# A change to a kernel

A Trainium2 kernel in raw Bass. Each change is traced through the code before it is run; then its result is given, and at the end why.

## The inputs

From the reference program:

~~~python
D_MODEL = 1024
BATCH = 1
SEQ = 256
DEPTH = 2
CHUNK = 64
N_META = 16
N_EVEN = (DEPTH + 1) // 2
N_ODD = DEPTH // 2
EPS = 1e-6
D_FF = 4 * D_MODEL
HG_HEADS = 4
HG_K = 128
HG_V = (D_MODEL // 2) // HG_HEADS
HG_KW = HG_HEADS * HG_K
HG_VW = HG_HEADS * HG_V
MLA_HEADS = 4
NOPE = 128
ROPE = 64
V_DIM = (D_MODEL // 2) // MLA_HEADS
QK_DIM = NOPE + ROPE
Q_RANK = 256
KV_RANK = 256
ROPE_THETA = 10000.0
Q_BLOCK = 128
IN_SPLITS = (HG_KW, 2 * HG_KW, 2 * HG_KW + HG_VW, 2 * HG_KW + 2 * HG_VW,
             2 * HG_KW + 2 * HG_VW + Q_RANK, 2 * HG_KW + 2 * HG_VW + Q_RANK + KV_RANK)
IN_COLS = 2 * HG_KW + 2 * HG_VW + Q_RANK + KV_RANK + ROPE
POOL_WINDOWS = (2, 4, 8, 16)
POOL_GROUPS = len(POOL_WINDOWS)
POOL_G = D_MODEL // POOL_GROUPS
N_A_LAYERS = DEPTH // 2
N_B_LAYERS = DEPTH - N_A_LAYERS
CONV_WIDTH = 3
N_HEADS = 8
HEAD_DIM = D_MODEL // (2 * N_HEADS)
V_HEAD_DIM = 2 * HEAD_DIM
QK_WIDTH = N_HEADS * 2 * HEAD_DIM
V_WIDTH = N_HEADS * V_HEAD_DIM
PLE_DIM = 256
def setup_inputs(seed=0):
    out = dict(first_inputs(seed))
    for name, value in second_inputs(seed + 1).items():
        if name != "x":
            out[name + "_2"] = value
    return out
def setup_inputs(seed=0):
    import zlib
    import numpy as np
    out = dict(_drawn_inputs(seed))
    spreads = {}
    factors = {'mlp_norm': 8.31,
     'hgrn_out_norm': 33.159,
     'mla_q_a_norm': 8.0,
     'mla_kv_a_norm': 8.0,
     'q_norm': 8.0,
     'k_norm': 8.0,
     'g_pre_ple_2': 41.216,
     'g_subln_2': 171.904,
     'pool_scale': 18.729,
     'g_pre_mix_2': 6.242,
     'g_post_mix_2': 36.174,
     'g_pre_ffn_2': 17.832,
     'g_post_ffn_2': 38.2,
     'g_post_ple_2': 38.679,
     'g_kv_2': 8.0,
     'rel_bias_2': 7.839,
     'diff_lambda_2': 4.13}
    for name, (base, spread) in spreads.items():
        noise = np.random.default_rng([zlib.crc32(name.encode()), seed]).standard_normal(out[name].shape)
        drawn = base * np.exp(spread * noise) if base else spread * noise
        out[name] = __import__('jax').numpy.asarray(drawn.astype(out[name].dtype))
    for name, factor in factors.items():
        out[name] = (out[name] * factor).astype(out[name].dtype)
    return out
~~~

## The kernel

This version passes the check below. Parts that the changes do not touch are left out, as marked.

~~~python
import math
from contextlib import ExitStack
import numpy as np
import concourse.bass as bass
from concourse import mybir
T = 272
NM = 16
S = 256
UW = 1024
NR = 4
NH = 7
FF2 = 2816
TILES = ((0, 16), (16, 144), (144, 272))
def weight_units():
# ... lines 15 to 40 left out
    for layer in range(2):
        proj("up", "w_mlp_up", layer, 0, 4096)
        for g in range(4):
            for kcs in blocks(32):
                if layer == 0 and g and kcs[0] == 16:
                    u.append(("pool", "pool_w", (0, g - 1), [0, 1], cols(0, 256)))
                for c in (256 * g, 256 * g + 128):
                    u.append(("down", "w_mlp_down", layer, kcs, cols(c, c + 128)))
        if layer == 0:
            u.append(("pool", "pool_w", (0, 3), [0, 1], cols(0, 256)))
    for layer in range(2):
# ... lines 52 to 70 left out
        for g in range(4):
            for kcs in blocks(22):
                for c in (256 * g, 256 * g + 128):
                    u.append(("fdown", "w_ffn_down_2", layer, kcs, cols(c, c + 128)))
# ... lines 75 to 89 left out
NG = _at
# ... lines 91 to 150 left out
        def then_inc(self, sem, by):
            return self
    INS = Ins()
    def activation(self, *a, **k):
        return Dry.INS
    tensor_tensor = tensor_scalar = scalar_tensor_tensor = tensor_copy = copy_predicated = activation
    tensor_tensor_scan = tensor_reduce = tensor_tensor_reduce = reciprocal = memset = matmul = transpose = dma_start = activation
    def wait_ge(self, sem, value):
        return None
# ... lines 160 to 164 left out
    def mark(self, engine, kind, idx, by):
        if kind not in self.sems:
            self.sems[kind] = self.make(kind)
        assert self.owner.setdefault(kind, engine) == engine, (kind, engine)
        self.count[kind] = self.count.get(kind, 0) + by
        key, now = (kind, *idx), (kind, self.count[kind])
        assert self.value.get(key, now) == now, key
        self.value[key] = now
        return self.sems[kind], by
    def also(self, event, same):
        self.value[event] = self.value[same]
class Engine:
    def __init__(self, name, e, sig):
        self.name, self.e, self.sig, self.seen, self.free, self.units = name, e, sig, {}, {}, 0
        self.dry = isinstance(e, Dry)
    def wait_ge(self, kind, *idx):
        if self.dry:
            return
        by, value = self.sig.value[(kind, *idx)]
        if self.seen.get(by, 0) < value:
            self.seen[by] = value
            self.e.wait_ge(self.sig.sems[by], value)
    def mark(self, kind, *idx):
        return self.sig.mark(self.name, kind, idx, 1)
    def mark_dma(self, kind, *idx):
        return self.sig.mark(self.name, kind, idx, 16)
# ... lines 191 to 218 left out
def program(nc, xin, pin, gains, cst, wpack, out):
    f32, f32r, u32 = mybir.dt.float32, mybir.dt.float32r, mybir.dt.uint32
    ALU, ACT, AX = mybir.AluOpType, mybir.ActivationFunctionType, mybir.AxisListType
    units = weight_units()
    offs, at = [], 0
    for un in units:
# ... lines 225 to 227 left out
    for n, un in enumerate(units):
        unit_at[un[0], sum(1 for m in units[:n] if m[0] == un[0])] = n
    NU = len(units)
    scratch = nc.dram_tensor("bias_rows", (8, 384), f32)
    ctx = ExitStack()
    with ctx:
# ... lines 234 to 237 left out
        X = sb("X", [128, 8, T])
        RAW = [sb(f"RAW{i}", [128, UW]) for i in range(NR)]
        WH = [sb(f"WH{i}", [128, UW], f32r) for i in range(NH)]
        WL = [sb(f"WL{i}", [128, UW], f32r) for i in range(NH)]
        G = sb("G", [128, NG])
# ... lines 243 to 261 left out
                    for buf in (UH, UL))
        PS = ctx.enter_context(nc.psum_tensor("PS", [128, 8, 512], f32))
        def g(name, j=0, p=128):
            return G[0:p, GAT[name] + j:GAT[name] + j + 1]
        def both(r):
            return r.unsqueeze(1).to_broadcast([128, 2, r.shape[1]])
        def X_(j, a=NM, b=T):
            return X[:, j, a:b]
        def load_unit(s, n):
            w = width(units[n])
            src = wpack[offs[n]:offs[n] + 128 * w].rearrange("(p n) -> p n", p=128)
            if n >= NR:
                s.wait_ge("wl", n - NR)
            s.e.dma_start(RAW[n % NR][:, 0:w], src).then_inc(*s.mark_dma(f"raw{n % NR}", n))
        def act_split(a, upto):
            while a.units < min(NU, upto):
                n, a.units = a.units, a.units + 1
                w = width(units[n])
                a.wait_ge(f"raw{n % NR}", n)
                if n >= NH:
                    a.wait_ge("used", n - NH)
                a.e.activation(WH[n % NH][:, 0:w], RAW[n % NR][:, 0:w], ACT.Copy).then_inc(*a.mark("wh", n))
        def dve_split(v, upto):
            while v.units < min(NU, upto):
                n, v.units = v.units, v.units + 1
                w = width(units[n])
                v.wait_ge("wh", n)
                v.e.tensor_tensor(WL[n % NH][:, 0:w], RAW[n % NR][:, 0:w], WH[n % NH][:, 0:w].bitcast(f32),
                                  ALU.subtract).then_inc(*v.mark("wl", n))
# ... lines 291 to 298 stand in the diff
                if short and not i:
                    t.e.matmul(o[:, 0:short], part(n, 1, kw, a, b), xh(kx)[:, 0:short], start=True, stop=True)
                for p, (hw, x) in enumerate(((1, xh), (1, xl), (0, xh))):
                    ins = t.e.matmul(o, part(n, hw, kw, a, b), x(kx), start=first and not i and not p,
                                     stop=last and i == len(kcs) - 1 and p == 2)
            return ins
        def products_rows(t, o, kcs, w, xh, xl, ready, between=None):
            ins = None
            for i, (n, kw, kx) in enumerate(kcs):
                t.wait_ge("wl", n)
                t.wait_ge(*ready(kx))
                for p, (x, hw) in enumerate(((xh, 1), (xl, 1), (xh, 0))):
                    ins = t.e.matmul(o, x(kx), part(n, hw, kw, 0, w), start=not i and not p,
                                     stop=i == len(kcs) - 1 and p == 2)
                if between is not None and i < len(kcs) - 1:
                    between(i)
            return ins
        pairs = [(k, k) for k in range(8)]
        def halves_of(n):
            return [(n + k // 4, k % 4, k) for k in range(8)]
        def keep_going(t, n, st=None, done=None):
            if done is not None:
                b = banks.at[done]
            else:
                b = banks.take(t, ("ones",), None) if st is None else banks.at["root", st] + 1
            if st is not None:
                t.wait_ge("rs", st)
            for _ in range(n):
                t.e.matmul(PS[:, b, 0:256], ONER[:, :], ONER[:, :].unsqueeze(1).to_broadcast([128, 2, 128]), start=True,
                           stop=True)
        def first_products(t, bs, xh, xl, ready, w):
            for _, n in bs:
                t.wait_ge("wl", n)
            for k in range(8):
                t.wait_ge(*ready(k))
                for x, (b, n) in enumerate(bs):
                    for p, (hw, x_) in enumerate(((1, xh), (1, xl), (0, xh))):
# ... lines 336 to 403 left out
            b = banks.at["root", st]
            a.wait_ge("sum", st)
            if w == T:
                a.e.activation(rooted(st, 0, NM), PS[0:NM, b, 1:2], ACT.Sqrt, bias=EPS[0:NM, 0:1], scale=1.0 / 1024)
            a.e.activation(rooted(st, 1, 128, 2), PS[:, b:b + 2, 0], ACT.Sqrt, bias=EPS[:, 0:1], scale=1.0 / 1024).then_inc(
                *a.mark("rs", st))
        def root_recip(v, st, w):
            v.wait_ge("rs", st)
            if w == T:
                v.e.reciprocal(rooted(st, 0, NM), rooted(st, 0, NM))
            v.e.reciprocal(rooted(st, 1, 128, 2), rooted(st, 1, 128, 2)).then_inc(*v.mark("rr", st))
        def root_spread(t, st, w):
            b = banks.at["root", st]
            t.wait_ge("rr", st)
            t.wait_ge("id")
            for x, (a, z) in token_blocks(w):
                ins = t.e.matmul(PS[:, b, a:z], rooted(st, x).to_broadcast([128, 128]), ID[:, 0:z - a], start=True, stop=True)
            ins.then_inc(*t.mark("rsp", st))
        def spread(st, w):
            return PS[:, banks.at["root", st], 0:w]
        def root_keep(a, st, i, w):
            a.wait_ge("rsp", st)
            a.e.activation(RR[i][:, 0:w], spread(st, w), ACT.Copy).then_inc(*a.mark("rk", st))
        def preload(a, func):
            a.wait_ge("ones", 1)
            a.e.activation(SM[:, 60:61], EPS[:, 0:1], func)
        def split_hi(a, key, hi, src, gc):
            a.e.activation(hi, src, ACT.Copy, scale=gc).then_inc(*a.mark("uh", *key))
        def split_lo(v, key, lo, src, gc, hi):
# ... lines 433 to 443 stand in the diff
            load_unit(s, 3)
        def gpsimd_start(p):
            p.e.memset(ONE[:, :], 1.0).then_inc(*p.mark("ones", 0))
            p.e.memset(EPS[:, :], 1e-6).then_inc(*p.mark("ones", 1))
            p.e.memset(RS[:, :], 1.0).then_inc(*p.mark("ones", 2))
        sc = ExitStack()
        C = sb("C", [128, NCA - 128], scope=sc)
        def c(name, a=0, b=None, p=128, p0=0):
            w = dict(CST)[name]
            at = CAT[name] - 128
            return C[p0:p, at + a:at + (w if b is None else b)]
        CO = sb("CO", [128, 64], scope=sc)
        Q, HG, LF, K, B, E, QB, KB = (sb(n, [128, 4, T], scope=sc) for n in ("Q", "HG", "LF", "K", "B", "E", "QB", "KB"))
        VT = sb("VT", [128, 3, 512], scope=sc)
        ATT = sb("ATT", [128, 8, 128], scope=sc)
        ATM = sb("ATM", [16, 4, 16], scope=sc)
        KT = sb("KT", [128, 3, 512], scope=sc)
        QN, KN = sb("QN", [128, 4, T], scope=sc), sb("KN", [128, 4, T], scope=sc)
        CQ = sb("CQ", [128, 4, T], scope=sc)
        CH = sb("CH", [128, 4, T], f32r, scope=sc)
        CL = sb("CL", [128, 4, T], f32r, scope=sc)
        KR = sb("KR", [64, 1, T], scope=sc)
        QR = sb("QR", [64, 4, T], scope=sc)
        VM = sb("VM", [128, 3, 512], scope=sc)
        STT = sb("STAT", [128, 3, 16], scope=sc)
        EL = sb("EL", [128, 4, 5], scope=sc)
        PM = sb("PM", [16, 4, 16], scope=sc)
        KRR, RT = CQ[0:64, :, :], TMA[0:64, :, :]
        RKV, OUTA, QE, KD = ACC[1][:, 0, :], K, Q, K
# ... lines 473 to 496 left out
                return [(v[:, :, 0:h], v[:, :, h:2 * h], v[:, :, h - 1:h])]
            return [(z[:, x, 16:T].rearrange("p (n s) -> p n s", s=2 * h)[:, :, 0:h],
                     z[:, x, 16:T].rearrange("p (n s) -> p n s", s=2 * h)[:, :, h:2 * h],
                     z[:, x, 16:T].rearrange("p (n s) -> p n s", s=2 * h)[:, :, h - 1:h]) for x in range(4)]
        def gpsimd_mixer(p):
            for i, (z, val) in enumerate(((QB[:, :, :], 0.0), (KB[:, :, :], 0.0), (ATT[:, :, :], 0.0), (ATM[:, :, :], 0.0),
                                          (E[:, :, :], 1.0))):
                p.e.memset(z, val).then_inc(*p.mark("zero", i))
            p.wait_ge("zero", 4)
            p.e.memset(E[:, :, 0:1], 0.0).then_inc(*p.mark("zero", 5))
            p.wait_ge("zero", 5)
            p.e.memset(E[:, :, 16:T:64], 0.0).then_inc(*p.mark("zero", 6))
            p.wait_ge("scan")
            for i in range(2, 6):
                h, ee = LEVELS[i], EB[i % 2]
                p.wait_ge("op", i - 2)
                for (bl, br, ref), (el, er, _) in zip(halves(B, h), halves(ee, h)):
                    rb = ref.to_broadcast(list(bl.shape))
                    p.e.tensor_tensor(el, rb, bl, ALU.subtract)
                    ins = p.e.tensor_tensor(er, br, rb, ALU.subtract)
                ins.then_inc(*p.mark("exg", i))
        def tensor_mixer(t):
            u_ready = (lambda k: ("ul", "m", k))
            def project(key, js, freed):
                for j in js:
                    n = unit_at[key, j]
                    z = len(units[n][4])
                    b = banks.take(t, (key, j), (freed, key, j))
                    products(t, PS[0:z, b, 0:T], n, pairs, 0, z, xh_full, xl_full, u_ready).then_inc(*t.mark("mix", key, j))
# ... lines 526 to 534 stand in the diff
                sig.also(("used", unit_at["hf", 0]), ("mix", "hf", 0))
                keep_going(t, 6, done=("ones",))
            def tile_with_root():
                n = unit_at["hf", 2]
                b = banks.take(t, ("hf", 2), ("ev", "hf", 2))
                products(t, PS[:, b, 0:T], n, pairs[0:4], 0, 128, xh_full, xl_full, u_ready, True, False)
                root_spread(t, "m", T)
                products(t, PS[:, b, 0:T], n, pairs[4:8], 0, 128, xh_full, xl_full, u_ready, False, True).then_inc(
                    *t.mark("mix", "hf", 2))
                sig.also(("used", n), ("mix", "hf", 2))
            def values(uu, i, between=None):
                n = unit_at["hi", 2 * uu]
                a, z = TILES[i]
                b = banks.take(t, ("hi", uu, i), ("vt", uu, i))
                products_rows(t, PS[0:z - a, b, 0:256], halves_of(n), 256, lambda k: UH[:, k, a:z],
                              lambda k: UL[:, k, a:z], u_ready, between).then_inc(*t.mark("mix", "hi", uu, i))
                if i == 2:
                    for x in range(2):
                        sig.also(("used", n + x), ("mix", "hi", uu, 2))
            def keys_turned():
                for i, (a, z) in enumerate(TILES):
                    t.wait_ge("kdec")
                    b = banks.take(t, ("kt", i), ("kt", i))
                    for hh in range(4):
                        ins = t.e.transpose(PS[0:z - a, b, 128 * hh:128 * hh + 128], KD[:, hh, a:z], ID[:, :])
                    ins.then_inc(*t.mark("mix", "kt", i))
            def intra(level, kb, qb):
                b = banks.take(t, ("att", level), ("att", level), 2)
                for hh in range(4):
# ... lines 564 to 601 left out
            def up(key, x, ks, m, freed):
                n = unit_at[key, x]
                b = banks.take(t, (key, x), freed, 4)
                for h in range(4):
                    ins = products(t, PS[0:m, b + h, 0:T], n, ks, m * h, m * h + m, lambda k: CH[:, k, :],
# ... lines 607 to 645 left out
            def gate_tile(x):
# ... lines 647 to 649 left out
                ins = products(t, PS[:, banks.at["hg", 3], 0:T], n, [(k, k) for k in ks], 0, 128, xh_full, xl_full, u_ready,
# ... lines 651 to 771 left out
            def wout(j, ks):
# ... lines 773 to 778 left out
                ins = products(t, PS[:, banks.at["wout", j], 0:T], n, [(k, k) for k in ks], 0, 128, xh_full, xl_full,
# ... lines 780 to 800 left out
        def scalar_mixer(a):
# ... lines 802 to 806 left out
            def values(uu, i):
                m = TILES[i][1] - TILES[i][0]
                a.wait_ge("mix", "hi", uu, i)
                a.wait_ge("rr", "m")
                a.e.activation(VT[0:m, i, 256 * uu:256 * uu + 256], PS[0:m, banks.at["hi", uu, i], 0:256], ACT.Copy,
                               scale=rooted("m", i, m)).then_inc(*a.mark("vt", uu, i))
            def latent(x, m):
                key = ("cq", "ckv")[x]
                src = PS[:, banks.at[key, m], 0:T]
                a.wait_ge("mix", key, m)
                a.e.activation(LSQ[:, 2 * x + m, :], src, ACT.Square).then_inc(*a.mark("lsq", 2 * x + m))
                a.e.activation(CH[:, 2 * x + m, :], src, ACT.Copy, scale=g(("qa", "kva")[x], m)).then_inc(
                    *a.mark("ch", 2 * x + m))
            def queries():
                b0 = banks.at["qup", 0]
                a.wait_ge("mix", "qup", 0)
                a.e.activation(QN[:, :, :], PS[:, b0:b0 + 4, 0:T], ACT.Copy).then_inc(*a.mark("qn"))
                a.wait_ge("scan")
                a.wait_ge("qn")
                a.e.activation(QSQ[:, :, :], QN[:, :, :], ACT.Square).then_inc(*a.mark("hsq", "q", 0))
            def query_rest():
                b1 = banks.at["qup", 1]
                a.wait_ge("mix", "qup", 1)
                a.e.activation(QR[:, :, :], PS[0:64, b1:b1 + 4, 0:T], ACT.Copy, scale=g("qr", 0, 64)).then_inc(*a.mark("qn", 1))
                a.e.activation(QRSQ[:, :, :], PS[0:64, b1:b1 + 4, 0:T], ACT.Square).then_inc(*a.mark("hsq", "q", 1))
            def value_rows():
                for i, (p0, z) in enumerate(TILES):
                    m = z - p0
                    a.wait_ge("mix", "vup", i)
# ... lines 836 to 847 stand in the diff
                    act_split(a, 2)
            for p in range(4):
                square(a, "m", 0, p, X[:, 2 * p:2 * p + 2, :], T)
            act_split(a, 4)
            a.wait_ge("ones", 2)
            root_sqrt(a, "m", T)
            root_keep(a, "m", 0, T)
            a.wait_ge("g")
            a.wait_ge("lb", 0)
            a.e.activation(E1, LO, ACT.Exp).then_inc(*a.mark("lba", 0))
            act_split(a, 9)
            a.wait_ge("ev", "hf", 3)
            a.e.activation(B[:, :, :], LF[:, :, :], ACT.Abs).then_inc(*a.mark("fgate", 0))
            a.wait_ge("fgate", 0)
            a.e.activation(B[:, :, :], B[:, :, :], ACT.Exp, scale=-1.0).then_inc(*a.mark("fgate", 1))
            a.wait_ge("lb", 4)
            a.e.activation(LOM, OM, ACT.Ln).then_inc(*a.mark("lba", 1))
            a.wait_ge("fgate", 1)
            a.e.activation(B[:, :, :], B[:, :, :], ACT.Ln, bias=1.0).then_inc(*a.mark("fgate", 2))
            act_split(a, 10)
            a.wait_ge("k1")
            a.e.activation(K[:, :, :], K[:, :, :], ACT.Exp, scale=-1.0).then_inc(*a.mark("fgate", 3))
            act_split(a, 12)
            a.wait_ge("lfmax")
            a.e.activation(B[:, :, :], B[:, :, :], ACT.Exp, scale=-1.0).then_inc(*a.mark("fgate", 4))
            a.wait_ge("fgate", 4)
            for h in range(4):
                a.e.activation(B[:, h, :], B[:, h, :], ACT.Ln, scale=LO[:, h:h + 1], bias=1.0).then_inc(
# ... lines 876 to 903 left out
            a.e.activation(RKV, PS[:, banks.at["hr", "l"], 0:T], ACT.Copy).then_inc(*a.mark("rkv"))
# ... lines 905 to 921 left out
            for i, (p0, z) in enumerate(TILES):
                a.wait_ge("mix", "kt", i)
                a.e.activation(KT[0:z - p0, i, :], PS[0:z - p0, banks.at["kt", i], :], ACT.Copy).then_inc(*a.mark("kt", i))
# ... lines 925 to 958 left out
            a.e.activation(UH[:, 0:4, :], OUTA[:, :, :], ACT.Copy).then_inc(*a.mark("uh", "o", 3))
            value_rows()
            def turn(hh):
# ... lines 962 to 964 left out
                a.e.activation(PT0[hh % 2], PS[0:16, banks.at["pt0", hh], 0:T], ACT.Copy).then_inc(*a.mark("pt0", hh))
# ... lines 966 to 978 left out
        def vector_mixer(v):
# ... lines 980 to 983 left out
            def exponents(i):
                h, ee = LEVELS[i], EB[i % 2]
                v.wait_ge("scan")
                for (bl, br, ref), (el, er, _) in zip(halves(B, h), halves(ee, h)):
                    rb = ref.to_broadcast(list(bl.shape))
                    v.e.tensor_tensor(el, rb, bl, ALU.subtract)
                    ins = v.e.tensor_tensor(er, br, rb, ALU.subtract)
# ... lines 991 to 1036 left out
            def latent(x, m):
                v.wait_ge("ch", 2 * x + m)
                v.e.scalar_tensor_tensor(out=CL[:, 2 * x + m, :], in0=PS[:, banks.at[("cq", "ckv")[x], m], 0:T],
                                         scalar=g(("qa", "kva")[x], m), in1=CH[:, 2 * x + m, :].bitcast(f32),
                                         op0=ALU.mult, op1=ALU.subtract).then_inc(*v.mark("cl", 2 * x + m))
# ... lines 1042 to 1096 left out
                    return
                v.wait_ge("st", ch - 1)
                v.wait_ge("el")
                for hh in range(4):
                    cs = slice(128 * hh, 128 * hh + 128)
                    ins = v.e.scalar_tensor_tensor(out=STS[ch][:, cs], in0=STS[ch - 1][:, cs], scalar=EL[:, hh, ch:ch + 1],
                                                   in1=PS[:, b, cs], op0=ALU.mult, op1=ALU.add)
                ins.then_inc(*v.mark("st", ch))
            def rotated(key, rr, nh):
                b = banks.at["rot", key]
                cb = c("cos", p=64).unsqueeze(1).to_broadcast([64, nh, T])
                sb_ = c("sin", p=64).unsqueeze(1).to_broadcast([64, nh, T])
                v.wait_ge("c")
                v.wait_ge(*(("qn", 1) if key == "q" else ("gr", key)))
                v.wait_ge("mix", "rot", key)
                v.e.tensor_tensor(rr, rr, cb, ALU.mult).then_inc(*v.mark("rcos", key))
                v.wait_ge(*(("hsum", "q") if key == "q" else ("rsum", "q")))
                v.e.tensor_tensor(RT[:, 0:nh, :], PS[0:64, b:b + nh, 0:T], sb_, ALU.mult).then_inc(*v.mark("rsin", key))
                v.wait_ge("rsin", key)
                v.wait_ge("rcos", key)
                v.e.tensor_tensor(rr, rr, RT[:, 0:nh, :], ALU.add).then_inc(*v.mark("rsum", key))
            def normed():
                b = banks.at["hr", "k"]
                v.wait_ge("mix", "hr", "k")
                v.wait_ge("gk")
                v.e.scalar_tensor_tensor(out=KN[:, :, :], in0=KN[:, :, :], scalar=GK, in1=PS[:, b:b + 4, 0:T],
                                         op0=ALU.mult, op1=ALU.mult)
                v.wait_ge("rsum", "k")
# ... lines 1125 to 1133 stand in the diff
            for p in range(4):
                add_squares(v, "m", 0, p, T)
            dve_split(v, 4)
            root_recip(v, "m", T)
            v.wait_ge("g")
            lbg = G[:, GAT["lb"]:GAT["lb"] + 4]
            v.e.tensor_tensor(LO, lbg, lbg, ALU.subtract).then_inc(*v.mark("lb", 0))
            v.wait_ge("rr", "m")
            r3 = rooted("m", 0, 128, 3)
            v.e.tensor_tensor(R2, r3, r3, ALU.mult).then_inc(*v.mark("r2"))
            v.e.tensor_tensor(GK, g("qn"), g("kn"), ALU.mult).then_inc(*v.mark("gk"))
            for h in range(4):
                dve_split(v, h + 5)
                divided("hf", h, LF)
            v.wait_ge("lba", 0)
            v.e.reciprocal(OM, E1).then_inc(*v.mark("lb", 1))
            v.wait_ge("lb", 1)
            v.e.tensor_tensor(LBv, E1, OM, ALU.mult).then_inc(*v.mark("lb", 2))
            v.wait_ge("lb", 2)
            v.e.tensor_tensor(LO, LBv, LBv, ALU.subtract).then_inc(*v.mark("lb", 3))
            v.wait_ge("lb", 3)
            v.e.tensor_scalar(OM, LO, -1.0, 1.0, ALU.mult, ALU.add).then_inc(*v.mark("lb", 4))
            dve_split(v, 9)
            divided("hq", 0, Q)
            divided("hq", 1, Q)
            v.wait_ge("fgate", 2)
            v.e.scalar_tensor_tensor(out=K[:, :, :], in0=LF[:, :, :], scalar=0.0, in1=B[:, :, :], op0=ALU.max,
                                     op1=ALU.add).then_inc(*v.mark("k1"))
            v.e.scalar_tensor_tensor(out=LF[:, :, :], in0=LF[:, :, :], scalar=0.0, in1=B[:, :, :], op0=ALU.min,
                                     op1=ALU.subtract).then_inc(*v.mark("lf", 0))
# ... lines 1164 to 1207 left out
            v.e.tensor_tensor(E[:, :, 0:16], B[:, :, 15:16].to_broadcast([128, 4, 16]), B[:, :, 0:16], ALU.subtract)
            for hh in range(4):
                v4 = (lambda z: z[:, hh, 16:T].rearrange("p (n s) -> p n s", s=64))
                ins = v.e.tensor_tensor(v4(E), v4(B)[:, :, 63:64].to_broadcast([128, 4, 64]), v4(B), ALU.subtract)
# ... lines 1212 to 1255 left out
            def scores(i):
# ... lines 1257 to 1259 left out
                if i == 0:
# ... lines 1261 to 1264 left out
                    v.e.tensor_reduce(mx, P[:, :, :], AX.X, ALU.max).then_inc(*v.mark("mx0", i))
                    v.wait_ge("mx0", i)
                    v.e.tensor_tensor(P[:, :, :], P[:, :, :], mx.unsqueeze(2).to_broadcast([16, 4, 16]), ALU.subtract).then_inc(
# ... lines 1268 to 1279 left out
            def probabilities(i):
                _, P, _, sm = block(i)
                v.wait_ge("pexp", i)
                if i == 0:
                    v.e.tensor_reduce(sm, P[:, :, :], AX.X, ALU.add).then_inc(*v.mark("sm0"))
# ... lines 1285 to 1302 left out
            v.e.tensor_tensor(UL[:, 0:4, :], OUTA[:, :, :], UH[:, 0:4, :].bitcast(f32), ALU.subtract).then_inc(
# ... lines 1304 to 1310 left out
            def attend(hh):
                v.wait_ge("uh", "o", 4 + hh)
                v.e.tensor_tensor(UL[:, 4 + hh, :], PS[:, banks.at["at", hh], 0:T], UH[:, 4 + hh, :].bitcast(f32),
                                  ALU.subtract).then_inc(*v.mark("ul", "o", 4 + hh))
# ... lines 1315 to 1322 left out
            for j in range(8):
# ... lines 1324 to 1327 left out
                v.e.tensor_tensor(X[:, j, :], X[:, j, :], PS[:, banks.at["wout", j], 0:T], ALU.add).then_inc(
# ... lines 1329 to 1348 left out
        def tensor_mlp(t, layer):
            st, w = f"mlp{layer}", T - TOK0[layer]
            xh, xl = (lambda k: mlp_input(layer, k)[0]), (lambda k: mlp_input(layer, k)[1])
# ... lines 1352 to 1354 left out
            first_products(t, bs, xh, xl, u_ready, w).then_inc(*t.mark("up", layer, 3))
# ... lines 1356 to 1358 left out
            for f in range(32):
                if f > 3:
                    b = banks.take(t, ("up", layer, f), ("relu", layer, f))
                    products(t, PS[:, b, 0:w], n0 + f, pairs, 0, 128, xh, xl, u_ready).then_inc(*t.mark("up", layer, f))
# ... lines 1363 to 1366 left out
            for gg in range(4):
                bs = [banks.take(t, ("down", layer, 2 * gg + m), ("res", st, 2 * gg + m)) for m in range(2)]
                for k0 in range(0, 32, 8):
                    for m in range(2):
                        n = unit_at["down", 32 * layer + 8 * gg + k0 // 4 + m]
                        products(t, PS[:, bs[m], 0:w], n, [(k, k0 + k) for k in range(8)], 0, 128, hh, hl,
# ... lines 1373 to 1376 left out
        def scalar_mlp(a, layer):
            st, w = f"mlp{layer}", T - TOK0[layer]
            for p in range(4):
# ... lines 1380 to 1385 left out
                square(a, st, 1, p, X[:, 2 * p:2 * p + 2, TOK0[layer]:T], w)
            n0 = unit_at["up", 32 * layer]
            act_split(a, n0 + NH)
            def steps(f):
# ... lines 1390 to 1393 left out
                a.e.activation(HH[layer][:, f, 0:w], tb, ACT.Copy).then_inc(*a.mark("hh", layer, f))
# ... lines 1395 to 1402 left out
            for i in range(32):
                act_split(a, unit_at["down", 32 * layer + i] + NH)
                if layer == 0:
                    gg = i // 8 - 1
                    if i == 4:
                        a.wait_ge("hl", 0, 31)
                        a.e.dma_start(BWF, cst[:, CAT["bw"]:CAT["bw"] + 1024]).then_inc(*a.mark_dma("bwf", 0))
                        a.e.dma_start(BW0F, cst[:, CAT["bw0"]:NC1]).then_inc(*a.mark_dma("bwf", 1))
                    if i == 7:
                        a.wait_ge("bwf", 1)
                        a.e.activation(BW[:, :], BWF, ACT.Copy)
                        a.e.activation(BW0[:, :], BW0F, ACT.Copy).then_inc(*a.mark("bw"))
                    if gg >= 0 and i % 8 == 1:
                        scalar_split_pool(a, (2 * gg, 2 * gg + 1))
                        square(a, "pool", 0, gg, X[:, 2 * gg:2 * gg + 2, :], T)
# ... lines 1418 to 1425 left out
        def vector_mlp(v, layer):
# ... lines 1427 to 1443 left out
            def low(f):
                v.wait_ge("hh", layer, f)
                v.e.tensor_tensor(HL[layer][:, f, 0:w], TB[layer][f % 8][:, 0:w], HH[layer][:, f, 0:w].bitcast(f32),
                                  ALU.subtract).then_inc(*v.mark("hl", layer, f))
# ... lines 1448 to 1513 left out
        def scalar_split_pool(a, js):
            for j in js:
                a.wait_ge("res", "mlp0", j)
                split_hi(a, ("pool", j), UH[:, j, :], X[:, j, :], g("mix1", j))
        def scalar_group(a, g_):
# ... lines 1519 to 1521 left out
            a.e.activation(VF[:, :, 256 * g_:256 * g_ + 256], src, ACT.Copy)
            a.e.activation(VF0[:, 256 * g_:256 * g_ + 256], PS[0:16, banks.at["pv0", g_], 0:256], ACT.Copy).then_inc(
# ... lines 1524 to 1533 left out
        def scalar_pool(a):
            a.wait_ge("acc", "pool", 1)
            a.free["sq", 1] = ("sum", "pool")
            for m in range(2):
                a.wait_ge("res", "mlp0", 6 + m)
                a.e.activation(SQ[1][:, m, :], X[:, 6 + m, :], ACT.Square).then_inc(*a.mark("sq", "pool", 3, m))
                scalar_split_pool(a, [6 + m])
            root_sqrt(a, "pool", T)
            def high(g0, g1):
# ... lines 1543 to 1547 left out
                for i, src, vh, _ in pool_parts(g0, g1):
                    a.e.activation(vh, src, ACT.Copy, scale=rooted("pool", i, 128 if i else 16)).then_inc(*a.mark("vh", g0, i))
# ... lines 1550 to 1552 left out
        def vector_split_pool(v, js):
            for j in js:
                split_lo(v, ("pool", j), UL[:, j, :], X[:, j, :], g("mix1", j), UH[:, j, :])
        def vector_pool(v):
# ... lines 1557 to 1559 left out
            def low(g0, g1):
                for i, src, vh, vl in pool_parts(g0, g1):
                    v.wait_ge("vh", g0, i if g0 < 3 or i == 0 else 2)
                    ins = v.e.scalar_tensor_tensor(out=vl, in0=src, scalar=rooted("pool", i, 128 if i else 16),
                                                   in1=vh.bitcast(f32), op0=ALU.mult, op1=ALU.subtract)
# ... lines 1565 to 1590 left out
        def tensor_output(t, key, st, freed, hh, hl, ready, blocks=((0, 8),), first=0):
            for gg in range(first, 4):
                bs = [banks.take(t, (st, 2 * gg + m), ("m", st, 2 * gg + m)) for m in range(2)]
                for bi, (k0, kn) in enumerate(blocks):
                    for m in range(2):
                        n = OUT_UNIT[st] + 2 * (len(blocks) * gg + bi) + m
                        products(t, PS[:, bs[m], 0:S], n, [(k, k0 + k) for k in range(kn)], 0, 128, hh, hl,
                                 ready, bi == 0, bi == len(blocks) - 1,
# ... lines 1599 to 1603 left out
        def scalar_output(a, name, st, nb=1):
            for gg in range(4):
# ... lines 1606 to 1608 left out
                for m in range(2):
# ... lines 1610 to 1622 left out
                    a.e.activation(M[:, j, :], src, ACT.Copy, scale=g(name, j)).then_inc(*a.mark("m", st, j))
# ... lines 1624 to 1643 left out
        def enter_scalar(a, st, prev, gain, fill):
            root_sqrt(a, prev, S)
            for p in range(4):
                fill(p)
                for j in (2 * p, 2 * p + 1):
                    a.wait_ge("x2", st, j)
                    split_hi(a, (st, j), UHS[:, j, 0:S], X_(j), g(gain, j))
                square(a, st, 0, p, X[:, 2 * p:2 * p + 2, NM:T], S)
        def add_normed(v, st, prev, j, n):
            ms, xs = XM[prev][:, j:j + n, :], X[:, j:j + n, NM:T]
# ... lines 1654 to 1661 left out
        def enter_vector(v, st, prev, gain, split=0, ahead=0):
            root_recip(v, prev, S)
            dve_split(v, split)
            for p in range(4):
# ... lines 1666 to 1670 left out
                for j in (2 * p, 2 * p + 1):
                    split_lo(v, (st, j), ULS[:, j, 0:S], X_(j), g(gain, j), UHS[:, j, 0:S])
# ... lines 1673 to 1681 left out
        def tensor_conv(t):
            u_ready = (lambda k: ("ul", "sc", k))
            n0 = unit_at["sc", 0]
            for gg in range(4):
                for part_ in range(3):
# ... lines 1687 to 1694 left out
                    elif gg or part_ == 2:
                        for m in range(2):
                            b = banks.take(t, ("sc", gg, part_, m), (("cp", "cpm", "cym")[part_], 2 * gg + m))
                            products(t, PS[:, b, 0:S], n + m, pairs, 0, 128, uh, ul, u_ready).then_inc(
# ... lines 1699 to 1704 left out
        def scalar_conv(a):
            for p in range(4):
                if p == 3:
                    a.wait_ge("down", 1, 3, 24, 1)
                    a.wait_ge("res", "mlp1", 7)
                    a.e.dma_start(PI[:, :, :], pin[0]).then_inc(*a.mark_dma("pin", 0))
# ... lines 1711 to 1713 left out
                square(a, "sc", 0, p, X[:, 2 * p:2 * p + 2, NM:T], S)
# ... lines 1715 to 1718 left out
            a.e.activation(RR[0][:, 0:S], spread("sc", S), ACT.Copy)
            a.e.activation(RR[1][:, 0:S], spread("sc", S), ACT.Square).then_inc(*a.mark("rk", "sc"))
            def hi(gg):
                for m in range(2):
                    j = 2 * gg + m
                    a.wait_ge("cyr", j)
                    a.e.activation(OH_[:, j, :], CY[j % 4][:, :], ACT.Copy).then_inc(*a.mark("oh", j))
            for gg in range(4):
                for part_ in range(3):
# ... lines 1728 to 1734 left out
                    if part_ == 1:
                        for m in range(2):
# ... lines 1737 to 1740 left out
                            a.e.activation(CY[j % 4][:, :], CP[j % 4][:, :], ACT.Copy, scale=g("sc", 3 * j + 2)).then_inc(
# ... lines 1742 to 1747 left out
        def vector_conv(v):
# ... lines 1749 to 1754 left out
            def low(gg):
                for m in range(2):
                    j = 2 * gg + m
                    v.wait_ge("oh", j)
                    v.e.scalar_tensor_tensor(out=OL_[:, j, :], in0=CY[j % 4][:, :], scalar=1.0, in1=OH_[:, j, :].bitcast(f32),
                                             op0=ALU.mult, op1=ALU.subtract).then_inc(*v.mark("ol", j))
# ... lines 1761 to 1813 left out
        SHORT_UP = ({3: 192, 4: 192, 10: 192}, {3: 192, 4: 192, 10: 192})
# ... lines 1815 to 1819 left out
        def tensor_ffn(t, layer):
            st, prev = f"ffn{layer}", BEFORE[layer]
            def embed(j0, j1):
                for j in range(j0, j1):
                    x, j_, last = (0, 0, 3) if j < 4 else (1, 4, 4) if j < 5 else (2, 5, 7)
                    n, at = unit_at["ple", 3 * layer + x], 128 * (j - j_)
                    b = banks.take(t, ("ple", layer, j), ("pe", layer, j))
                    products(t, PS[:, b, 0:S], n, [(0, 0), (1, 1)], at, at + 128,
                             lambda k: PH[:, k, :], lambda k: PL[:, k, :], lambda k: ("ul", "p", layer)).then_inc(
                                 *t.mark("ple", layer, j))
                    if j == last:
# ... lines 1831 to 1838 left out
            for u in range(22):
# ... lines 1840 to 1846 left out
                elif u == 2:
                    for m in range(2):
# ... lines 1849 to 1852 left out
                        products(t, PS[:, b, 0:S], n + m, pairs[0:4], 0, 128, uh, ul, u_ready, True, False)
# ... lines 1854 to 1857 left out
                        products(t, PS[:, b, 0:S], n + m, pairs[4:8], 0, 128, uh, ul, u_ready, False, True).then_inc(
                            *t.mark("ffn", layer, u, m))
                elif u > 2:
# ... lines 1861 to 1865 left out
                    for m in range(2):
                        b = b0 + m if u > 3 else banks.take(t, ("ffn", layer, u, m), ("fz", layer, u, m))
                        products(t, PS[:, b, 0:S], n + m, pairs, 0, 128, uh, ul, u_ready,
                                 short=0 if m else SHORT_UP[layer].get(u, 0)).then_inc(*t.mark("ffn", layer, u, m))
# ... lines 1870 to 1883 left out
            for u in range(4):
# ... lines 1885 to 1892 left out
                elif u > 1:
                    for m in range(2):
                        b = banks.take(t, ("gate", layer, u, m), ("gz", layer, u, m))
                        products(t, PS[:, b, 0:S], n + m, pairs[0:4], 0, 128, uh, ul, g_ready, True, False)
                        if (u, m) == (2, 0):
                            root_spread(t, st, S)
                        products(t, PS[:, b, 0:S], n + m, pairs[4:8], 0, 128, uh, ul, g_ready, False, True).then_inc(
# ... lines 1900 to 1902 left out
        def scalar_ffn(a, layer):
# ... lines 1904 to 1906 left out
            def embed(j0, j1):
                for j in range(j0, j1):
                    a.wait_ge("ple", layer, j)
                    a.e.activation(MM2[:, j, :], PS[:, banks.at["ple", layer, j], 0:S], ACT.Copy).then_inc(
# ... lines 1911 to 1918 left out
            if layer == 0:
                a.wait_ge("ul", "p", 0)
                a.e.dma_start(PI[:, :, :], pin[1]).then_inc(*a.mark_dma("pin", 1))
# ... lines 1922 to 1927 left out
            def high(gg):
                for m in range(2):
                    f = 2 * gg + m
                    a.wait_ge("prod", layer, f)
                    a.e.activation(FH[layer][:, f, :], YB[layer][:, f % 6, :], ACT.Copy).then_inc(*a.mark("fh", layer, f))
# ... lines 1933 to 1938 left out
            for u in range(25):
# ... lines 1940 to 1947 left out
                for m in range(2 if u < 22 else 0):
# ... lines 1949 to 1955 left out
                    a.e.activation(y, FZ[layer][:, (2 * u + m) % 4, :], ACT.Copy,
# ... lines 1957 to 1998 left out
        def embed_gain(a, layer, u):
            for j in (2 * u, 2 * u + 1):
                a.wait_ge("sq", f"ple{layer}", u, j % 2)
                a.e.activation(MM2[:, j, :], MM2[:, j, :], ACT.Copy, scale=g(f"gqp{layer}", j)).then_inc(
                    *a.mark("m", f"ple{layer}", j))
        def vector_ffn(v, layer):
# ... lines 2005 to 2020 left out
            def low(gg):
                f = 2 * gg
                v.wait_ge("fh", layer, f + 1)
                v.e.tensor_tensor(FL[layer][:, f:f + 2, :], YB[layer][:, f % 6:f % 6 + 2, :],
                                  FH[layer][:, f:f + 2, :].bitcast(f32), ALU.subtract).then_inc(*v.mark("fl", layer, f))
                sig.also(("fl", layer, f + 1), ("fl", layer, f))
            for u in range(25):
# ... lines 2028 to 2048 left out
                for k in (1, 2) if 0 < u < 23 else ():
                    p, half = u - 1, (u - 1) % 2
                    for m in range(2):
                        f = 2 * (p // 2) + m
                        y = YB[layer][:, f % 6, :] if half else GB[layer][:, f % 4, :]
                        z = FZ[layer][:, (2 * p + m) % 4, :]
                        v.wait_ge(*(("tap0", layer, p, m) if k == 1 else ("tap", layer, p, m, 1)))
                        v.e.scalar_tensor_tensor(out=y[:, k:S], in0=z[:, 0:S - k], scalar=g(name, 3 * (f + 22 * half) + 2 - k),
# ... lines 2057 to 2115 left out
        def tensor_diff(t):
# ... lines 2117 to 2134 left out
            for j in range(8):
                if j > 3:
                    b = banks.take(t, ("k", j), ("kh", j))
                    products(t, PS[:, b, 0:S], n0 + j, pairs, 0, 128, uh, ul, u_ready, short=192 if j == 5 else 0).then_inc(
# ... lines 2139 to 2145 left out
            def query(j):
                n = unit_at["q", j]
                b = banks.put(t, BQ, ("q", j), ("qh", j))
                products(t, PS[:, b, 0:S], n, pairs, 0, 128, lambda k: XH[:, k, :], lambda k: XL[:, k, :],
                         lambda k: ("ul", "qx", k)).then_inc(*t.mark("dif", "q", j))
                sig.also(("used", n), ("dif", "q", j))
            def value(s):
                uu, half = s // 2, s % 2
                n = unit_at["v", s]
                for i in range(2):
                    b = BV + i if half else banks.put(t, BV + i, ("v", uu, i), ("v", uu, i))
                    t.wait_ge("wl", n)
                    for kw in range(4):
                        k = 4 * half + kw
# ... lines 2160 to 2213 left out
            def output(k):
                t.wait_ge(*o_ready(k))
                for x in range(4):
                    b = banks.at["do", x] if k else banks.put(t, x, ("do", x), ("m", "do", x))
                    t.wait_ge("wl", n0 + x)
# ... lines 2219 to 2241 left out
            tensor_output(t, "mix", "do", ("mr", "ffn1", 6), uh, ul, o_ready, first=2)
        def scalar_diff(a):
            end_diff(a)
            a.e.dma_start(HOT[:, :], cst[0:33, CAT["oh"]:CAT["oh"] + 384]).then_inc(*a.mark_dma("c2"))
            n0 = unit_at["k", 0]
            def between(p):
# ... lines 2248 to 2250 left out
                if p == 1:
                    a.wait_ge("dif", "gr")
                    a.e.activation(GR[:, :], PS[0:8, banks.at["gr",], 0:384], ACT.Copy, scale=-1.0).then_inc(*a.mark("gr0"))
                    a.wait_ge("gr0")
                    a.e.dma_start(scratch.ap()[:, :], GR[:, :]).then_inc(*a.mark_dma("bias"))
# ... lines 2256 to 2262 left out
            a.e.dma_start(HB[:, :, :], rows).then_inc(*a.mark_dma("hb"))
# ... lines 2264 to 2271 left out
            def turn(h):
# ... lines 2273 to 2276 left out
                a.e.activation(AT[k][:, :], PS[:, banks.at["t", h], 0:384], ACT.Copy).then_inc(*a.mark("dat", h))
            def value(uu):
                for i in range(2):
                    a.wait_ge("dif", "v", 2 * uu + 1, i)
                    a.wait_ge("rr", "kv")
                    a.e.activation(V[:, i, 256 * uu:256 * uu + 256], PS[:, banks.at["v", uu, i], 0:256], ACT.Copy,
# ... lines 2283 to 2307 left out
            def normed(h, n):
# ... lines 2309 to 2311 left out
                a.e.activation(UHS[:, h:h + n, 0:S], src, ACT.Copy, scale=GS).then_inc(*a.mark("uh", "dif", h))
# ... lines 2313 to 2344 left out
        def vector_diff(v):
            end_diff(v)
            v.e.memset(RBX[32:33, :], 1.0)
            v.e.tensor_copy(RBX[0:32, :], G[0:32, GAT["rb"]:GAT["rb"] + 8]).then_inc(*v.mark("rbx"))
# ... lines 2349 to 2425 left out
            def normed(h, n):
                src = PS[:, banks.at["n", h], 0:256 * n].rearrange("p (m t) -> p m t", m=n)
                v.wait_ge("uh", "dif", h)
                v.e.scalar_tensor_tensor(out=ULS[:, h:h + n, 0:S], in0=src, scalar=GS, in1=UHS[:, h:h + n, 0:S].bitcast(f32),
                                         op0=ALU.mult, op1=ALU.subtract).then_inc(*v.mark("ul", "dif", h))
            for s in range(8):
# ... lines 2432 to 2443 left out
                else:
                    v.wait_ge("lame")
                    v.e.tensor_tensor(SM[:, 40:41], SM[:, 39:40], SM[:, 38:39], ALU.subtract).then_inc(*v.mark("lam", 2))
# ... lines 2447 to 2482 left out
        def vector_end(v):
            root_recip(v, "ple1", S)
            v.wait_ge("rsp", "ple1")
            for p in range(4):
                xs, ms = X[:, 2 * p:2 * p + 2, NM:T], MM2[:, 2 * p:2 * p + 2, :]
# ... lines 2488 to 2525 left out
        def sync_program(s):
            sync_start(s)
            for n in range(NR, NU):
                load_unit(s, n)
                if n == NR + 1:
                    s.e.dma_start(C[:, :], cst[:, 128:NCA]).then_inc(*s.mark_dma("c"))
            for p in range(4):
                s.wait_ge("x2", "end", p)
                s.e.dma_start(out[:, 2 * p:2 * p + 2, :], X[:, 2 * p:2 * p + 2, NM:T]).then_inc(*s.mark_dma("out", p))
# ... lines 2535 to 2559 left out
def lay_out(inp):
# ... lines 2561 to 2565 left out
    xin = np.ascontiguousarray(x.T.reshape(8, 128, T).transpose(1, 0, 2))
    pin = np.ascontiguousarray(f["p_2"][:, 0].transpose(0, 2, 1).reshape(2, 2, 128, S).transpose(0, 2, 1, 3))
    G = np.zeros((128, NG), np.float32)
    def put(name, a):
        G[:a.shape[0], GAT[name]:GAT[name] + a.shape[1]] = a
# ... lines 2571 to 2595 left out
    for key, name, idx, kcs, cols in weight_units():
        a = f[name] if idx is None else f[name][idx]
        a = a.reshape(-1, 128, a.shape[-1])[kcs][:, :, cols].transpose(1, 0, 2)
        parts.append(np.ascontiguousarray(a).reshape(-1))
    return {"xin": xin, "pin": pin, "gains": G, "cst": constants(), "wpack": np.concatenate(parts)}
# ... lines 2601 to 2611 left out
~~~

## The check

Each version is built for the chip and then run in the instruction-level simulator with its race detector on. The run must end, and the outputs must be finite and agree with the reference within bounds. A version can fail by a data race, a semaphore race, a deadlock, NaN or inf, wrong values, a read of memory that it has not written, or a refusal by the build. The simulator fills memory that was never written with NaN and refuses most reads of bytes that still belong to an earlier tile.

## Change 1, to the kernel above

~~~diff
--- before.py
+++ after.py
@@ -291,8 +291,9 @@
         def part(n, hi, k, a, b):
             w = len(units[n][4])
             return (WH if hi else WL)[n % NH][:, k * w + a:k * w + b]
-        def products(t, o, n, kcs, a, b, xh, xl, ready, first=True, last=True, short=0):
-            t.wait_ge("wl", n)
+        def products(t, o, n, kcs, a, b, xh, xl, ready, first=True, last=True, short=0, split=True):
+            if split:
+                t.wait_ge("wl", n)
             ins = None
             for i, (kw, kx) in enumerate(kcs):
                 t.wait_ge(*ready(kx))
@@ -433,11 +434,13 @@
             v.wait_ge("uh", *key)
             v.e.scalar_tensor_tensor(out=lo, in0=src, scalar=gc, in1=hi.bitcast(f32), op0=ALU.mult,
                                      op1=ALU.subtract).then_inc(*v.mark("ul", *key))
+        def first_unit(x):
+            return wpack[0:128 * UW].rearrange("(p n) -> p n", p=128)[:, 512 * x:512 * x + 512]
         def sync_start(s):
-            load_unit(s, 0)
-            s.e.dma_start(X[:, 2:4, :], xin[:, 2:4, :]).then_inc(*s.mark_dma("xp1"))
+            s.e.dma_start(RAW[0][:, 0:512], first_unit(0)).then_inc(*s.mark_dma("raw0", "half"))
+            s.e.dma_start(RAW[0][:, 512:UW], first_unit(1)).then_inc(*s.mark_dma("raw0", 0))
+            s.e.dma_start(X[:, 4:6, :], xin[:, 4:6, :]).then_inc(*s.mark_dma("xp2"))
             load_unit(s, 1)
-            s.e.dma_start(X[:, 6:8, :], xin[:, 6:8, :]).then_inc(*s.mark_dma("xp3"))
             s.e.dma_start(ID[:, :], cst[:, CAT["id"]:CAT["id"] + 128]).then_inc(*s.mark_dma("id"))
             load_unit(s, 2)
             s.e.dma_start(G[:, 8:NG], gains[:, 8:NG]).then_inc(*s.mark_dma("g"))
@@ -526,9 +529,10 @@
                     sig.also(("used", n), ("mix", key, j))
             def first_tile():
                 b = banks.take(t, ("hf", 0), ("ev", "hf", 0))
+                t.wait_ge("wl", "half")
                 for k in range(8):
                     ins = products(t, PS[:, b, 0:T], unit_at["hf", 0], [(k, k)], 0, 128, xh_full, xl_full, u_ready, k == 0,
-                                   k == 7)
+                                   k == 7, split=k > 3)
                     if k < 7:
                         keep_going(t, 1, done=("ones",))
                 ins.then_inc(*t.mark("mix", "hf", 0))
@@ -836,12 +840,17 @@
                     a.e.activation(VM[0:m, i, :], PS[0:m, banks.at["vup", i], 0:512], ACT.Copy,
                                    scale=LAT[0:m, 1, i:i + 1]).then_inc(*a.mark("vm", i))
             a.e.dma_start(G[:, 0:8], gains[:, 0:8]).then_inc(*a.mark_dma("gm"))
-            for p in (0, 2):
+            for p in (0, 1, 3):
                 a.e.dma_start(X[:, 2 * p:2 * p + 2, :], xin[:, 2 * p:2 * p + 2, :]).then_inc(*a.mark_dma(f"xp{p}"))
             preload(a, ACT.Sqrt)
-            act_split(a, 1)
+            a.units = 1
+            a.wait_ge("raw0", "half")
+            a.e.activation(WH[0][:, 0:512], RAW[0][:, 0:512], ACT.Copy).then_inc(*a.mark("wh", "half"))
             a.wait_ge("gm")
             for j in range(8):
+                if j == 2:
+                    a.wait_ge("raw0", 0)
+                    a.e.activation(WH[0][:, 512:UW], RAW[0][:, 512:UW], ACT.Copy).then_inc(*a.mark("wh", 0))
                 a.wait_ge(f"xp{j // 2}")
                 split_hi(a, ("m", j), UH[:, j, :], X[:, j, :], g("mix0", j))
                 if j == 5:
@@ -1125,9 +1134,16 @@
                 v.wait_ge("mix", "hs", "k")
                 v.e.tensor_tensor(KRR, KR[:, 0:1, :].to_broadcast([64, 4, T]), PS[0:64, b:b + 4, 0:T], ALU.mult).then_inc(
                     *v.mark("rope", "k"))
-            dve_split(v, 1)
+            v.units = 1
+            v.wait_ge("wh", "half")
+            v.e.tensor_tensor(WL[0][:, 0:512], RAW[0][:, 0:512], WH[0][:, 0:512].bitcast(f32), ALU.subtract).then_inc(
+                *v.mark("wl", "half"))
             v.wait_ge("gm")
             for j in range(8):
+                if j == 2:
+                    v.wait_ge("wh", 0)
+                    v.e.tensor_tensor(WL[0][:, 512:UW], RAW[0][:, 512:UW], WH[0][:, 512:UW].bitcast(f32),
+                                      ALU.subtract).then_inc(*v.mark("wl", 0))
                 v.wait_ge(f"xp{j // 2}")
                 split_lo(v, ("m", j), UL[:, j, :], X[:, j, :], g("mix0", j), UH[:, j, :])
             dve_split(v, 2)
~~~

### Trace

1. The diff, hunk by hunk.
- Hunk 1: `products` gains `split=True`; with `split=False` it omits `t.wait_ge("wl", n)`.
- Hunk 2: unit 0 arrives in `RAW[0]` as two DMAs, columns 0:512 and 512:1024, marked `("raw0","half")` and `("raw0",0)`. The sync queue now carries xp2 and drops xp1 and xp3.
- Hunk 3: `first_tile` waits for `("wl","half")` and passes `split=k > 3`.
- Hunk 4: the scalar queue carries xp0, xp1 and xp3. `act_split(a, 1)` becomes `a.units = 1` plus two half copies into `WH[0]`.
- Hunk 5: `dve_split(v, 1)` becomes `v.units = 1` plus two half subtractions into `WL[0]`.

2. Hunk 1, `split`. Does any other caller lose its wait? The default is True, and the only printed caller with another value is `first_tile`. Its trips k=0..3 skip the wait and its trips k=4..7 keep it. With 128 columns per k block, `part(n, hw, kw, 0, 128)` reads `k * w : k * w + 128`. Trip 0 reads 0:128, trip 3 reads 384:512, trip 4 reads 512:640 and trip 7 reads 896:1024. The skipped trips stay inside the first half. The line `first=..., k == 0, k == 7` is unchanged, so the accumulation flags are as before.

3. Hunk 2, sources and shapes. `first_unit(x)` takes `wpack[0:128 * UW]` as p rows of 1024, then columns 512x to 512x+512. Unit 0 sits at offset 0. `first_tile` uses `unit_at["hf", 0]` with eight k blocks of 128, which is a width of 1024. The order of `weight_units` for that part is left out, but `load_unit(s, 0)` followed by splitting unit 0 before `first_tile` fits it. Both DMAs have equal source and destination shapes, [128, 512], and together cover all 1024 columns. The two destinations are disjoint, so the DMAs do not conflict in bytes.

4. Hunk 2, semaphore values. `mark_dma` calls `sig.mark(..., 16)`, where the count is kept per kind and `kind` is `"raw0"` for both.
- First DMA: the count becomes 16, so `value[("raw0","half")] = ("raw0", 16)`.
- Second DMA: the count becomes 32, so `value[("raw0",0)] = ("raw0", 32)`.
- Unit 4 through `load_unit`: the count becomes 48.

The owner assertion holds, since all three are issued by the sync engine. Names and values are consistent for the builder.

5. Does anything separate the two DMAs? In `sync_start` the second `dma_start` follows the first with no wait between them. Both are in flight together on one semaphore. The Trainium skill's DMA page says that a DMA's 16 increments come from up to 16 engines finishing independently, that completion is not FIFO per issuing engine, and that when two DMAs in flight share one semaphore a wait for the earlier one's total can pass before it has fully landed, because the later one's increments fill the count.

6. Who waits at the intermediate value? Scalar executes `a.wait_ge("raw0", "half")`, which is `wait_ge(raw0, 16)`. Of the 32 increments that can arrive, any 16 satisfy it. For example, 12 of the first DMA plus 4 of the second give 16 while four engines of the first DMA have not landed. The next line, `a.e.activation(WH[0][:, 0:512], RAW[0][:, 0:512], ACT.Copy)`, reads all 128 partitions of the first half. Does another wait cover it? Before this line scalar has only issued its own DMAs (gm, xp0, xp1, xp3) and run `preload`, which waits for `("ones", 1)`. None of these concerns `RAW[0]`. The suspicion stays open: different increments can meet this wait.

7. Is this pattern already in the passing code? `RAW[n % NR]` is reloaded only after `s.wait_ge("wl", n - NR)`, and wl n follows the raw wait for that unit, so each raw semaphore has one DMA in flight at a time. For `bwf`, two DMAs share a semaphore but the printed wait is `("bwf", 1)`, the full total of 32. The `pin` loads lie far apart, the second after `("ul", "p", 0)`. The X parts have four separate kinds, xp0 to xp3. The added `half` wait is therefore the only printed one at a partial total of a semaphore with two DMAs in flight.

8. The second-half wait. `a.wait_ge("raw0", 0)` at j == 2 asks for 32. That is every increment outstanding on raw0, because unit 4 is loaded only after `("wl", 0)`. This one is sound. The `seen` dictionary goes from 16 to 32, so the wait is really emitted.

9. Hunk 4, order on scalar. `("wh","half")` is value 1 and `("wh",0)` is value 2, both incremented by ScalarE, whose queue the Trainium skill calls strict FIFO. `a.units = 1` makes the later `act_split(a, 2)` start at n=1, waiting for raw1. X parts: p in (0, 1, 3) on scalar and xp2 on sync cover 0:8 exactly once, each kind with one owner and one DMA. `split_hi` waits for `f"xp{j // 2}"`, so the moved loads are still awaited by their readers.

10. Hunk 5, order on vector. `v.wait_ge("wh","half")` is wh ≥ 1 and precedes the read of `WH[0]` 0:512. At j == 2, `v.wait_ge("wh", 0)` is wh ≥ 2 and precedes the second half; scalar had by then waited for raw0 ≥ 32, which covers `RAW[0]` 512:1024. The marks give `("wl","half")` = 1 and `("wl",0)` = 2. `v.units = 1` makes `dve_split(v, 2)` handle n=1 next. The operands are SBUF at partition 0 with f32 bitcasts as in `dve_split`, so they are legal in the same way.

11. Hunk 3, tensor side. `t.wait_ge("wl", "half")` is wl ≥ 1. It precedes trips 0 to 3, and it implies the `WH[0]` first half too, because the subtraction waited for wh. At k=4 `wl` ≥ 2 is awaited before columns 512:640. Can this cycle? Scalar's j == 2 copy needs only raw0. Vector's needs only wh 0. Tensor's k=2 needs `("ul","m",2)`, which follows wl 0 on vector. No arrow runs back to sync or scalar, so there is no deadlock here.

12. Weighing. Shapes, coverage of X, and the wh and wl chains close. The one fault is the wait of step 6: raw0 ≥ 16 can be met by a mixture of increments from two unordered DMAs. This holds on every schedule as a structural ambiguity, whether or not the bytes happen to arrive in time. It is also the first consumer wait on raw0. The data hazard, a read of `RAW[0]` 0:512 before it has landed, follows from the same ambiguity and depends on timing. The forecast is that the race detector reports the semaphore first. The remaining doubt is whether the detector treats two DMAs of one queue as ordered.

Verdict before the run: it fails with a semaphore race (chance of passing: 8 in 100).

### Result

The version failed with a semaphore race.

~~~text
SemaphoreRace: Activation (I-845) waits for semaphore $247 s_raw0 >= 16, which can be met by SP (I-52) (incremented it to 16) and also by SP (I-53) (incremented it to 32): on hardware the wait may pass after either.
~~~

## Trying a fix

Step 6 found it: Activation's wait on `s_raw0` >= 16 is the "half" wait; SP's I-52 and I-53 are the half DMAs. The first half needs a completion count free of that mixture; kind `c`, whose only printed DMA comes later, supplies it without another semaphore.

~~~diff
--- before.py
+++ after.py
@@ -438,5 +438,5 @@
             return wpack[0:128 * UW].rearrange("(p n) -> p n", p=128)[:, 512 * x:512 * x + 512]
         def sync_start(s):
-            s.e.dma_start(RAW[0][:, 0:512], first_unit(0)).then_inc(*s.mark_dma("raw0", "half"))
+            s.e.dma_start(RAW[0][:, 0:512], first_unit(0)).then_inc(*s.mark_dma("c", "half"))
             s.e.dma_start(RAW[0][:, 512:UW], first_unit(1)).then_inc(*s.mark_dma("raw0", 0))
             s.e.dma_start(X[:, 4:6, :], xin[:, 4:6, :]).then_inc(*s.mark_dma("xp2"))
@@ -845,5 +845,5 @@
             preload(a, ACT.Sqrt)
             a.units = 1
-            a.wait_ge("raw0", "half")
+            a.wait_ge("c", "half")
             a.e.activation(WH[0][:, 0:512], RAW[0][:, 0:512], ACT.Copy).then_inc(*a.mark("wh", "half"))
             a.wait_ge("gm")
~~~

The half wait becomes c >= 16. The load of `C` follows sync's wait for wl of unit 1, which descends through wl and wh from that half wait, so its increments cannot race it. Readers of `C` now wait for 32, the full total; raw0 carries one DMA at a time. The risks are a left-out use of kind `c` that assumes 16, and a second fault hidden by the first. Both seem small. Chance of passing: 88 in 100.

The patched version passed the check.

The run confirms that the half wait and raw0 no longer race, and that `c` can carry both DMAs; the patched version was not run on a chip. The patch cures the fault: the load of `C` is issued only after sync's wait for wl of unit 1, itself behind the half wait. It gives up no printed overlap, since only the count behind waits for `c` rises. The other hunks passed together with it, none tested alone.

## Why change 1 failed

The rule is in the Trainium skill's DMA page: a wait for an earlier DMA's total does not show that it has landed while a later DMA, in flight together with it, increments the same semaphore.

In the version before the change, unit 0 was one DMA, and its buffer's reload waits for `("wl", n - NR)`, so raw0 had one DMA in flight.

A chip could be harmed: the wait may pass with parts of the first half not landed, so the copy may read stale bytes (not run).

The trace in hindsight. The forecast was right. Steps 4 to 6 decided it, and step 8 correctly separates the sound wait at the full total.

Step 11 says "No arrow runs back to sync or scalar". The code has `s.wait_ge("wl", n - NR)` on sync for n >= 4 and `a.wait_ge("used", n - NH)` on scalar for n >= 7. No cycle follows, because units 0 to 3 are loaded without such a wait and scalar's half copies of unit 0 stand behind waits for DMAs and for `("ones", 1)` only, none of which needs vector or tensor. The first of these arrows is also what orders the load of `C` behind the half wait in the patched version.

Step 2 calls the line with `k == 0` and `k == 7` unchanged. The diff edits it to add `split=k > 3`; the two flags themselves are unchanged, so the step's conclusion stands.

Step 3's placing of `hf` 0 as unit 0 rests on left-out lines. The result settles step 12's doubt for this wait: the detector does not treat the increments of these two DMAs of one queue as ordered.

To carry over. When one load is split into two DMAs so that its first part can be used early, check every other DMA that increments the early wait's semaphore and that the wait does not count. It must be issued after that wait has passed, or after the increments that the wait counts have arrived. While both parts are in flight together on one semaphore, only a wait for the full total is sound.
